# A change to a kernel

A Trainium2 kernel in Tile. Each change is traced through the code before it is run; then its result is given, and at the end why.

## The inputs

From the reference program:

~~~python
D_MODEL = 1024
BATCH = 1
SEQ = 256
DEPTH = 2
CHUNK = 64
EPS = 1e-6
CONV_CH = D_MODEL // 2
CONV_WIDTH = 31
GLA_HEADS = 4
GLA_DK = D_MODEL // 16
GLA_DV = D_MODEL // 8
GLA_GATE_RANK = 16
GLA_GATE_TAU = 16.0
FOX_HEADS = 16
FOX_HD = D_MODEL // FOX_HEADS
Q_BLOCK = 128
PEER_HEADS = 8
PEER_NKEYS = 128
PEER_N = PEER_NKEYS * PEER_NKEYS
PEER_QDIM = 256
PEER_TOPK = 16
PEER_TOKEN_BLOCK = 128
EVEN_IN = 2 * CONV_CH + 2 * GLA_HEADS * GLA_DK + 2 * GLA_HEADS * GLA_DV + GLA_GATE_RANK
ODD_IN = 3 * FOX_HEADS * FOX_HD + FOX_HEADS
DEPTH_2 = 1
N_Q_HEADS = 8
N_KV_HEADS = 2
HEAD_DIM = 64
Q_GROUP = N_Q_HEADS // N_KV_HEADS
ATT_WIDTH = N_Q_HEADS * HEAD_DIM
KV_WIDTH = N_KV_HEADS * HEAD_DIM
WINDOW = 128
ATT_BLOCK = 128
SGU_WIDTH = D_MODEL // 2
SGU_GROUPS = 8
SGU_GROUP_DIM = SGU_WIDTH // SGU_GROUPS
SGU_CHUNK = 128
N_BRANCHES = 2
IN_WIDTH = ATT_WIDTH + 2 * KV_WIDTH + 2 * SGU_WIDTH + N_BRANCHES * D_MODEL
D_FF = 256 * ((8 * D_MODEL // 3 + 255) // 256)
def setup_inputs(seed=0):
    out = dict(first_inputs(seed))
    for name, value in second_inputs(seed + 1).items():
        if name != "x":
            out[name + "_2"] = value
    return out
def setup_inputs(seed=0):
    import zlib
    import numpy as np
    out = dict(_drawn_inputs(seed))
    spreads = {}
    factors = {'ev_conv_ln_b': 4.533,
     'ev_gate_b': 2.918,
     'od_q_norm_g': 4.445,
     'od_k_norm_g': 4.658,
     'ffn_norm': 3.79,
     'q_norm_2': 8.0,
     'k_norm_2': 8.0,
     'sinks_2': 115.264,
     'sgu_norm_2': 5.371,
     'conv_b_2': 4.786,
     'b_s_2': 3.157,
     'ffn_norm_2': 2.836}
    for name, (base, spread) in spreads.items():
        noise = np.random.default_rng([zlib.crc32(name.encode()), seed]).standard_normal(out[name].shape)
        drawn = base * np.exp(spread * noise) if base else spread * noise
        out[name] = jnp.asarray(drawn.astype(out[name].dtype))
    for name, factor in factors.items():
        out[name] = (out[name] * factor).astype(out[name].dtype)
    return out
~~~

## The kernel

This version passes the check below. Parts that the changes do not touch are left out, as marked.

~~~python
from collections import deque
from contextlib import ExitStack
import numpy as np
import concourse.bass as bass
import concourse.tile as tile
from concourse import mybir
from concourse._compat import with_exitstack
F32 = mybir.dt.float32
F32R = mybir.dt.float32r
BF16 = mybir.dt.bfloat16
I32 = mybir.dt.int32
U32 = mybir.dt.uint32
AF = mybir.ActivationFunctionType
OP = mybir.AluOpType
AX = mybir.AxisListType
PSUM = bass.MemoryType.PSUM
P = 128
S = 256
D = 1024
KD = 8
EPS = 1e-6
NEG = -1e30
NFF = 22
NUP = 44
CONVW = 31
NCAND = 50
NCH = 128
LEVELS = (32, 16, 8, 4, 2, 1)
ACT_HOT = 3
G_COST = 1500
E_SLACK = 2000
CONV_PE = 8
U_SLACK = 1500
def _cols(v):
    return np.asarray(v).reshape(-1, P).T
def _blk_t(w):
    c = w.shape[1] // P
    return w.reshape(KD, P, c, P).transpose(2, 1, 0, 3).reshape(c, P, KD * P)
def _layout_cols():
    names = [("ev_norm", 8), ("od_norm", 8), ("ffn0", 8), ("ffn1", 8), ("mix2", 8), ("ffn2", 8),
             ("convw", 4 * CONVW), ("convb", 4), ("lng", 4), ("lnb", 4), ("glag", 1),
             ("odq", 1), ("odk", 1), ("q2", 1), ("k2", 1), ("sinks", 8),
             ("cw2", 3 * NUP), ("cb2", NUP), ("fgb", 16)]
    off, at = {}, 0
    for n, w in names:
        off[n] = (at, w)
        at += w
    return off, at
COLS, NCOLS = _layout_cols()
def _head_perm():
    order = []
    for i in range(4):
        for h in (i, i + 4):
            order.extend(range(h * 64, (h + 1) * 64))
    return np.array(order)
def _constants():
    i = np.arange(P)
    ident = np.eye(P, dtype=np.float32)
    ones = np.ones((P, P), np.float32)
# ... lines 60 to 71 left out
    qi = i[:, None]
    kj = np.arange(2 * P)[None, :]
    dist = qi + P - kj
    valid = (dist >= 0) & (dist < P)
    slopes = np.exp2(-8.0 * (np.arange(8, dtype=np.float32) + 1.0) / 8)
    alibi = np.where(valid[:, None, :], -slopes[None, :, None] * dist[:, None, :].astype(np.float32), NEG)
    sel = np.zeros((P, 16, P), np.float32)
    for h in range(16):
        sel[h, h, :] = 1.0
    return {
        "c_base": np.concatenate([ident, ones, bd64, upper, tri64, iota, causal], 1).astype(np.float32),
        "c_lmask": lmask,
        "c_alibi": alibi.astype(np.float32).reshape(P, 8 * 2 * P),
        "c_sel": sel[:16].reshape(16, 16 * P),
    }
def _pairs():
    out = []
    for a in range(16):
        for b in range(16):
            if (a + 1) * (b + 1) <= 16:
                out.append((a, b))
    return out
assert len(_pairs()) == NCAND
def host_layout(v):
# ... lines 96 to 98 left out
    def rep(a, n):
        return np.broadcast_to(np.asarray(a).reshape(1, -1), (P, n))
    two = lambda a: np.concatenate([a, a]).reshape(P, 1)
    parts = {
# ... lines 103 to 105 left out
        "convw": v["ev_conv_w"][0].reshape(CONVW, 4, P).transpose(2, 1, 0).reshape(P, 4 * CONVW),
        "convb": _cols(v["ev_conv_b"][0]), "lng": _cols(v["ev_conv_ln_g"][0]),
        "lnb": _cols(v["ev_conv_ln_b"][0]), "glag": _cols(v["ev_gla_norm_g"][0]),
        "odq": two(v["od_q_norm_g"][0]), "odk": two(v["od_k_norm_g"][0]),
        "q2": two(v["q_norm_2"][0]), "k2": two(v["k_norm_2"][0]),
# ... lines 111 to 150 left out
STREAM = [("s_even", 28), ("s_wq0", 16), ("s_u0", NCH), ("s_v0", NCH), ("s_odd", 32), ("s_wq1", 16),
          ("s_u1", NCH), ("s_v1", NCH), ("s_mix2", 46), ("s_up", NUP), ("s_down", NFF)]
class Background:
    def __init__(self):
        self.q = deque()
        self.credit = 0.0
    def add(self, gen):
        self.q.append(gen)
    def _one(self):
        try:
            return next(self.q[0])
        except StopIteration:
            self.q.popleft()
            return 0.0
    def run(self, ns):
        if not self.q:
            self.credit = 0.0
            return
        self.credit += ns
        while self.q and self.credit > 0:
            self.credit -= self._one()
    def drain(self):
        while self.q:
            self._one()
        self.credit = 0.0
class Flow:
    def __init__(self):
        self.active = []
    def add(self, gen):
        self.active.append(gen)
    def step(self):
        self.active = [g for g in self.active if next(g, self) is not self]
    def drain(self):
        while self.active:
            self.step()
class Stream:
    def __init__(self, nc, pool, aps, raw, parts, look):
        self.nc, self.pool, self.aps = nc, pool, aps
        self.raw_n, self.parts_n, self.look = raw, parts, look
        self.raws, self.split = deque(), deque()
        self.i_dma = self.i_split = self.i_use = 0
        self.n = len(aps)
    def _dma(self):
        t = self.pool.tile([P, D], F32, tag="w_raw", name="w_raw", bufs=self.raw_n)
        self.nc.sync.dma_start(t, self.aps[self.i_dma])
        self.raws.append(t)
        self.i_dma += 1
    def _split(self):
        nc = self.nc
        while self.i_dma < min(self.n, self.i_split + self.raw_n):
            self._dma()
        raw = self.raws.popleft()
        hi = self.pool.tile([P, D], F32R, tag="w_hi", name="w_hi", bufs=self.parts_n)
        lo = self.pool.tile([P, D], F32R, tag="w_lo", name="w_lo", bufs=self.parts_n)
        nc.scalar.activation(hi, raw, AF.Copy)
        nc.vector.tensor_sub(lo, raw, hi.bitcast(F32))
        self.split.append((hi, lo))
        self.i_split += 1
    def prime(self):
        while self.i_split < min(self.n, self.i_use + self.look):
            self._split()
    def get(self):
        self.i_use += 1
        while self.i_split < min(self.n, self.i_use + self.look):
            self._split()
        return self.split.popleft()
@with_exitstack
def body(ctx: ExitStack, tc: tile.TileContext, a, out, phases=(0, 6)):
    nc = tc.nc
    ctx.enter_context(tc.manual_schedule())
    base = ctx.enter_context(tc.tile_pool(name="base", bufs=1))
    ring = ctx.enter_context(tc.tile_pool(name="ring", bufs=1))
    psum = ctx.enter_context(tc.tile_pool(name="psum", bufs=1, space=PSUM))
    def pj(name="pj"):
        return psum.tile([P, 512], F32, tag="pj", name=name, bufs=2)
    def pa(name="pa"):
        return psum.tile([P, 512], F32, tag="pa", name=name, bufs=2)
    def acc(i, name="acc"):
        return psum.tile([P, 512], F32, tag=f"acc{i}", name=f"{name}{i}")
    xT = base.tile([P, KD, S], F32, name="xT")
    cols = base.tile([P, NCOLS], F32, name="cols")
    cb = base.tile([P, 7 * P], F32, name="cb")
    epst = base.tile([P, 1], F32, name="epst")
    for k in range(0, KD, 2):
        nc.sync.dma_start(xT[:, k:k + 2], a["xT"][:, k:k + 2])
    nc.scalar.dma_start(cb, a["c_base"])
    nc.scalar.dma_start(cols, a["colp"])
    scr = base.tile([P, 1], F32, name="scr")
    nc.vector.memset(epst, EPS)
    ident, ones, bd64, upper, tri64, iota, causal = [cb[:, i * P:(i + 1) * P] for i in range(7)]
    def col(name, i=0, n=1):
        at, w = COLS[name]
        assert i + n <= w
        return cols[:, at + i:at + i + n]
    aps = []
    for name, n in STREAM:
        for i in range(n):
            aps.append(a[name][i])
    st = Stream(nc, ring, aps, raw=3, parts=3, look=2)
    bg = Background()
    flow = Flow()
    def mm(o, l, r, start, stop):
        nc.tensor.matmul(o, l, r, start=start, stop=stop, skip_group_check=True)
    def mm3(o, l, r, start, stop):
        mm(o, l[0], r[0], start, False)
        mm(o, l[0], r[1], False, False)
        mm(o, l[1], r[0], False, stop)
    def split_to(hi, lo, src):
        nc.scalar.activation(hi, src, AF.Copy)
        nc.vector.tensor_sub(lo, src, hi.bitcast(F32))
    def new_h(pool):
        return (pool.tile([P, KD, S], F32R, name="h_hi", tag="h_hi"),
                pool.tile([P, KD, S], F32R, name="h_lo", tag="h_lo"))
    def preload(func):
        nc.scalar.activation(scr, epst, func)
    def bcast_rows(o, src):
        nc.tensor.transpose(o, src.to_broadcast([P, P]), ident)
    def norm_h(pool, gain, room=None):
        h = new_h(pool)
        if room is None:
            room = pool.tile([P, KD, S], F32, name="n_room")
        ps = pa("n_ps")
        for k in range(KD):
            nc.scalar.activation(room[:, k], xT[:, k], AF.Square)
            for tb in range(2):
                mm(ps[:, tb:tb + 1], room[:, k, tb * P:(tb + 1) * P], ones[:, 0:1], k + tb == 0, k == KD - 1)
        rs = base.tile([P, 2], F32, name="n_rs", tag="n_rs")
        nc.scalar.activation(rs, ps[:, 0:2], AF.Sqrt, bias=epst, scale=1.0 / D)
        nc.vector.reciprocal(rs, rs)
        rb = pa("n_rb")
        for tb in range(2):
            bcast_rows(rb[:, tb * P:(tb + 1) * P], rs[:, tb:tb + 1])
        if st.i_use == 0:
            st.prime()
        for k in range(KD + 1):
            if k < KD:
                nc.vector.scalar_tensor_tensor(room[:, k], xT[:, k], col(gain, k), rb[:, :S],
                                               op0=OP.mult, op1=OP.mult)
                nc.scalar.activation(h[0][:, k], room[:, k], AF.Copy)
            if k > 0:
                nc.vector.tensor_sub(h[1][:, k - 1], room[:, k - 1], h[0][:, k - 1].bitcast(F32))
        return h
    def proj_t(h, o, ks=tuple(range(KD)), w=None, w_off=0):
        if w is None:
            w = st.get()
        for k in ks:
            wk = [t[:, w_off + k * P:w_off + (k + 1) * P] for t in w]
            mm3(o, wk, [t[:, k] for t in h], k == ks[0], k == ks[-1])
    def out_proj(y, ks=tuple(range(KD))):
        for n in range(KD):
            ps = pj("wo")
            proj_t(y, ps[:, :S], ks)
            residual(n, ps[:, :S])
            if n == KD - 3:
                preload(AF.Sqrt)
    def proj_small(h, w, o, m):
        for k in range(KD):
            wk = [t[:, k * m:(k + 1) * m] for t in w]
            mm3(o, wk, [t[:, k] for t in h], k == 0, k == KD - 1)
    def residual(n, ps):
        nc.vector.tensor_add(xT[:, n], xT[:, n], ps)
    def even():
        with ExitStack() as es:
            sp = es.enter_context(tc.tile_pool(name="ev", bufs=1))
            tp = es.enter_context(tc.tile_pool(name="ev_t", bufs=2))
            gw = sp.tile([P, KD * 16], F32, name="glrw")
            gw2 = sp.tile([17, S], F32, name="gw2")
            lmask = sp.tile([P, 7, P], F32, name="lmask")
            nc.gpsimd.dma_start(gw, a["glrw"])
            nc.gpsimd.dma_start(gw2, a["gw2"])
            nc.gpsimd.dma_start(lmask, a["c_lmask"].rearrange("p (l t) -> p l t", l=7))
            h = norm_h(sp, "ev_norm")
            f2 = lambda t: t.rearrange("p a b -> p (a b)")
            y = (sp.tile([P, KD, S], F32R, name="y_hi"), sp.tile([P, KD, S], F32R, name="y_lo"))
            ub = sp.tile([P, 4, 30 + S], F32, name="ub")
            yc = sp.tile([P, 4, S], F32, name="yc")
            yp = sp.tile([P, 4, S], F32, name="yp")
            nc.vector.memset(ub[:, :, 0:30], 0.0)
            kT = sp.tile([P, 2, S], F32, name="kT")
            qT = sp.tile([P, 2, S], F32, name="qT")
            bT = sp.tile([P, 2, S], F32, name="bT")
            vn = sp.tile([P, 2, 512], F32, name="vn")
            sr = sp.tile([P, 4, S], F32, name="sr")
            eb = sp.tile([P, 2, S], F32, name="eb")
            qe = sp.tile([P, 2, S], F32, name="qe")
            kd = sp.tile([P, 2, S], F32, name="kd")
            kdn = sp.tile([P, 2, S], F32, name="kdn")
            stt = sp.tile([P, 2, 3, P], F32, name="state")
            zs = [sp.tile([P, 2, S], F32, name=f"z{half}") for half in LEVELS]
            def decays():
                gws = (sp.tile([P, KD * 16], F32R, name="gws_h"), sp.tile([P, KD * 16], F32R, name="gws_l"))
                split_to(gws[0], gws[1], gw)
                yield
                glr = sp.tile([17, S], F32, name="glr")
                nc.vector.memset(glr, 1.0)
                ps = pa("glr_ps")
                proj_small(h, gws, ps[:16, :S], 16)
                yield
                nc.scalar.activation(glr[:16], ps[:16, :S], AF.Copy)
                yield
                la = sp.tile([P, 2, S], F32, name="la")
                ps = pa("z_ps")
                for tb in range(2):
                    mm(ps[:, tb * S:(tb + 1) * S], glr[:, tb * P:(tb + 1) * P], gw2, tb == 0, tb == 1)
                yield
                zab = tp.tile([P, 512], F32, name="zab", tag="t512")
                nc.scalar.activation(zab, ps, AF.Abs)
                nc.scalar.activation(zab, zab, AF.Exp, scale=-1.0)
                nc.scalar.activation(zab, zab, AF.Ln, bias=1.0)
                nc.vector.scalar_tensor_tensor(f2(la), ps, 0.0, zab, op0=OP.min, op1=OP.subtract)
                yield
                ps = pa("b_ps")
                for p in range(2):
                    for tb in range(2):
                        mm(ps[:, p * S + tb * P:p * S + (tb + 1) * P], la[:, tb, p * P:(p + 1) * P], tri64,
                           p + tb == 0, p + tb == 2)
                yield
                nc.vector.tensor_copy(f2(bT), ps)
                yield
            def conv(c):
                nc.vector.tensor_scalar(yc[:, c], ub[:, c, CONV_PE:CONV_PE + S], col("convw", c * CONVW + CONV_PE),
                                        col("convb", c), op0=OP.mult, op1=OP.add)
                yield 300
                for j in range(CONV_PE + 1, CONVW):
                    nc.vector.scalar_tensor_tensor(yc[:, c], ub[:, c, j:j + S], col("convw", c * CONVW + j),
                                                   yc[:, c], op0=OP.mult, op1=OP.add)
                    yield 400
            def conv_pe(c, pe):
                for j in range(CONV_PE):
                    dg = tp.tile([P, P], F32, name="dg", tag="dg", bufs=4)
                    nc.scalar.activation(dg, ident, AF.Copy, scale=col("convw", c * CONVW + j))
                    mm(pe, dg, ub[:, c, j:j + S], j == 0 and c % 2 == 0, j == CONV_PE - 1)
                    if j % 2:
                        yield
                nc.scalar.activation(yp[:, c], pe, AF.Copy)
            flow.add(decays())
            pe = [acc(2, "pe"), acc(3, "pe")]
            for c in range(4):
                pv = pj("aval")
                proj_t(h, pv[:, :S])
                flow.step()
                bg.run(E_SLACK)
                pg = pj("agate")
                proj_t(h, pg[:, :S])
                sg = tp.tile([P, S], F32, name="sg", tag="t256")
                nc.scalar.activation(sg, pg[:, :S], AF.Sigmoid)
                nc.vector.tensor_mul(ub[:, c, 30:], pv[:, :S], sg)
                bg.add(conv(c))
                flow.add(conv_pe(c, pe[c // 2][:, (c % 2) * S:(c % 2 + 1) * S]))
                flow.step()
                bg.run(E_SLACK)
            for t, scale in ((kT, 1.0), (qT, 0.125)):
                for p in range(2):
                    ps = pj("kq")
                    proj_t(h, ps[:, :S])
                    nc.scalar.activation(t[:, p], ps[:, :S], AF.Copy, scale=scale)
                    flow.step()
                    bg.run(E_SLACK)
            flow.drain()
            def levels():
                nc.scalar.activation(f2(eb), f2(bT), AF.Exp)
                b4 = f2(bT).rearrange("p (c t) -> p c t", t=64)
                nc.vector.tensor_sub(f2(kd).rearrange("p (c t) -> p c t", t=64),
                                     b4[:, :, 63:64].to_broadcast([P, 8, 64]), b4)
                nc.scalar.activation(f2(kd), f2(kd), AF.Exp)
                nc.vector.tensor_mul(f2(qe), f2(qT), f2(eb))
                nc.vector.tensor_mul(f2(kd), f2(kd), f2(kT))
                yield
                ps = pa("kd_ps")
                for tb in range(2):
                    for p in range(2):
                        nc.tensor.transpose(ps[:, tb * S + p * P:tb * S + (p + 1) * P],
                                            kd[:, p, tb * P:(tb + 1) * P], ident)
                nc.scalar.activation(f2(kdn), ps, AF.Copy)
                v4 = lambda t, half: f2(t).rearrange("p (b s t) -> p b s t", s=2, t=half)
                for half, z in zip(LEVELS, zs):
                    nb = 512 // (2 * half)
                    bb = f2(bT).rearrange("p (b t) -> p b t", t=2 * half)
                    nc.vector.tensor_sub(f2(z).rearrange("p (b t) -> p b t", t=2 * half), bb,
                                         bb[:, :, half - 1:half].to_broadcast([P, nb, 2 * half]))
                    zz = v4(z, half)
                    nc.scalar.activation(zz[:, :, 0], zz[:, :, 0], AF.Exp, scale=-1.0)
                    nc.scalar.activation(zz[:, :, 1], zz[:, :, 1], AF.Exp)
                    if half in (16, 4):
                        yield
                yield
                for half, z in zip(LEVELS, zs):
                    zz = v4(z, half)
                    nc.vector.tensor_mul(zz[:, :, 0], zz[:, :, 0], v4(kT, half)[:, :, 0])
                    nc.vector.tensor_mul(zz[:, :, 1], zz[:, :, 1], v4(qT, half)[:, :, 1])
                    if half in (16, 4):
                        yield
            flow.add(levels())
            va = [acc(0, "va"), acc(1, "va")]
            for j in range(4):
                w = st.get()
                for kk in range(2):
                    k = 2 * j + kk
                    for tb in range(2):
                        hk = [t[:, k, tb * P:(tb + 1) * P] for t in h]
                        mm3(va[tb], hk, [t[:, kk * 512:(kk + 1) * 512] for t in w], k == 0, k == KD - 1)
                flow.step()
                bg.run(E_SLACK)
            for tb in range(2):
                nc.scalar.activation(vn[:, tb], va[tb], AF.Copy)
            flow.drain()
            def states():
                for c in range(3):
                    tb, r = divmod(c, 2)
                    ps = pa("s_ps")
                    for p in range(2):
                        for e in range(2):
                            hd = 2 * p + e
                            mm(ps[e * 64:(e + 1) * 64, p * P:(p + 1) * P],
                               kdn[r * 64:(r + 1) * 64, tb, hd * 64:(hd + 1) * 64],
                               vn[r * 64:(r + 1) * 64, tb, hd * P:(hd + 1) * P], p == 0, True)
                    for p in range(2):
                        if c == 0:
                            nc.vector.tensor_copy(stt[:, p, 0], ps[:, p * P:(p + 1) * P])
                        else:
                            nc.vector.scalar_tensor_tensor(stt[:, p, c], stt[:, p, c - 1],
                                                           eb[:, p, c * 64 + 63:c * 64 + 64],
                                                           ps[:, p * P:(p + 1) * P], op0=OP.mult, op1=OP.add)
                    yield
            zl = [(z, z) for z in zs] + [(kT, qT)]
            oT = [acc(0, "oT"), acc(1, "oT")]
            started = set()
            def inner(hd, tb):
                p, e = divmod(hd, 2)
                pr = slice(e * 64, (e + 1) * 64)
                ts = slice(tb * P, (tb + 1) * P)
                pm = [pj("pm"), pa("pm")] if tb else [acc(2, "pm"), acc(3, "pm")]
                for l, (za, zb) in enumerate(zl):
                    mm(pm[l // 4][:, (l % 4) * P:(l % 4 + 1) * P], za[pr, p, ts], zb[pr, p, ts],
                       l % 4 == 0, True)
                yield
                sm = tp.tile([P, 7, P], F32, name="sm", tag="sm", bufs=3)
                nc.vector.tensor_mul(f2(sm[:, :4]), pm[0], f2(lmask[:, :4]))
                nc.vector.tensor_mul(f2(sm[:, 4:]), pm[1][:, :3 * P], f2(lmask[:, 4:]))
                yield
                for l in range(7):
                    mm(oT[p][:, e * S + tb * P:e * S + (tb + 1) * P], vn[:, tb, hd * P:(hd + 1) * P], sm[:, l],
                       p not in started, l == 6)
                    started.add(p)
                for c in (2 * tb, 2 * tb + 1):
                    if c > 0:
                        mm(oT[p][:, e * S + c * 64:e * S + (c + 1) * 64], stt[pr, p, c - 1],
                           qe[pr, p, c * 64:(c + 1) * 64], False, True)
                yield
            flow.add(states())
            for hd in range(4):
                ps = pj("r")
                proj_t(h, ps[:, :S])
                nc.scalar.activation(sr[:, hd], ps[:, :S], AF.Silu)
                flow.step()
                bg.run(2000)
                for tb in range(2):
                    flow.add(inner(hd, tb))
                    flow.step()
                    bg.run(2000)
            preload(AF.Sqrt)
            flow.drain()
            ps = pa("o_ps")
            for p in range(2):
                sq = tp.tile([P, 512], F32, name="osq", tag="t512")
                nc.scalar.activation(sq, oT[p], AF.Square)
                for i in range(4):
                    mm(ps[:, 4 * p + i:4 * p + i + 1], sq[:, i * P:(i + 1) * P], ones[:, 0:1], p + i == 0, True)
            rs = tp.tile([P, 8], F32, name="ors", tag="ors")
            nc.scalar.activation(rs, ps[:, 0:8], AF.Sqrt, bias=epst, scale=1.0 / P)
            nc.vector.reciprocal(rs, rs)
            bg.run(3000)
            for p in range(2):
                rb = acc(2 + p, "rb")
                for i in range(4):
                    bcast_rows(rb[:, i * P:(i + 1) * P], rs[:, 4 * p + i:4 * p + i + 1])
                g = f2(sr[:, 2 * p:2 * p + 2])
                nc.vector.tensor_mul(g, g, rb)
                t = tp.tile([P, 512], F32, name="oy", tag="t512")
                nc.vector.scalar_tensor_tensor(t, oT[p], col("glag"), g, op0=OP.mult, op1=OP.mult)
                split_to(f2(y[0][:, 4 + 2 * p:6 + 2 * p]), f2(y[1][:, 4 + 2 * p:6 + 2 * p]), t)
            bg.drain()
            nc.vector.tensor_add(f2(yc), f2(yc), f2(yp))
            st2 = tp.tile([P, 4], F32, name="cst", tag="cst")
            ps = pa("mu_ps")
            for c in range(4):
                for tb in range(2):
                    mm(ps[:, tb:tb + 1], yc[:, c, tb * P:(tb + 1) * P], ones[:, 0:1], c + tb == 0, c == 3)
            nc.vector.tensor_scalar(st2[:, 0:2], ps[:, 0:2], 1.0 / 512, None, op0=OP.mult)
            mb = pa("mu_b")
            for tb in range(2):
                bcast_rows(mb[:, tb * P:(tb + 1) * P], st2[:, tb:tb + 1])
            sq = sp.tile([P, 4, S], F32, name="csq")
            ps = pa("var_ps")
            for c in range(4):
                nc.vector.tensor_sub(yc[:, c], yc[:, c], mb[:, :S])
                nc.scalar.activation(sq[:, c], yc[:, c], AF.Square)
                for tb in range(2):
                    mm(ps[:, tb:tb + 1], sq[:, c, tb * P:(tb + 1) * P], ones[:, 0:1], c + tb == 0, c == 3)
            nc.scalar.activation(st2[:, 2:4], ps[:, 0:2], AF.Sqrt, bias=epst, scale=1.0 / 512)
            preload(AF.Silu)
            nc.vector.reciprocal(st2[:, 2:4], st2[:, 2:4])
            rb = pa("rs_b")
            for tb in range(2):
                bcast_rows(rb[:, tb * P:(tb + 1) * P], st2[:, 2 + tb:3 + tb])
            for c in range(4):
                nc.vector.tensor_mul(yc[:, c], yc[:, c], rb[:, :S])
                nc.scalar.activation(sq[:, c], yc[:, c], AF.Silu, scale=col("lng", c), bias=col("lnb", c))
                split_to(y[0][:, c], y[1][:, c], sq[:, c])
            out_proj(y, (4, 5, 6, 7, 0, 1, 2, 3))
    def peer(l):
        with ExitStack() as es:
            sp = es.enter_context(tc.tile_pool(name=f"pe{l}", bufs=1))
            tp = es.enter_context(tc.tile_pool(name=f"pe_t{l}", bufs=2))
            X = sp.tile([P, NCH, S], F32, name="X")
            NT = 12
            tail = X.rearrange("p c t -> p (c t)")
            cur = [NCH * S]
            def carve(n):
                cur[0] -= n
                return tail[:, cur[0]:cur[0] + n]
            qT = carve(16 * S).rearrange("p (b t) -> p b t", b=16)
            keys = carve(16 * P)
            sc = carve(32 * P).rearrange("p (b t n) -> p b t n", b=16, t=2)
            sc2 = [carve(P) for _ in range(2)]
            v16 = carve(512).rearrange("p (t e h r) -> p t e h r", t=2, e=2, h=8)
            i16 = carve(512).rearrange("p (t e h r) -> p t e h r", t=2, e=2, h=8)
            iu = carve(512).bitcast(U32).rearrange("p (t e h r) -> p t e h r", t=2, e=2, h=8)
            cand = carve(16 * NCAND).rearrange("p (g n) -> p g n", n=NCAND)
            pay = carve(16 * NCAND).rearrange("p (g n) -> p g n", n=NCAND)
            cand2 = [carve(NCAND) for _ in range(2)]
# ... lines 582 to 593 left out
            routed = sp.tile([P, 4, S], F32, name="routed")
            e1T, ne1T, e2T, gT = [routed[:, i] for i in range(4)]
            def topk(b, tb):
                e, hd = b % 2, b // 2
                s, s2 = sc[:, b, tb], sc2[tb]
                vv, ii = v16[:, tb, e, hd], iu[:, tb, e, hd]
                nc.vector.max(vv[:, 0:8], s)
                nc.vector.match_replace(s2, vv[:, 0:8], s, -3.0e38)
                nc.vector.max(vv[:, 8:16], s2)
                yield 600
                nc.vector.max_index(ii[:, 0:8], vv[:, 0:8], s)
                nc.vector.max_index(ii[:, 8:16], vv[:, 8:16], s2)
                yield 400
            def route():
                nc.vector.tensor_copy(i16.rearrange("p t e h r -> p (t e h r)"),
                                      iu.rearrange("p t e h r -> p (t e h r)"))
                nc.vector.tensor_scalar(i16[:, :, 0].rearrange("p t h r -> p t (h r)"),
                                        i16[:, :, 0].rearrange("p t h r -> p t (h r)"), 128.0, None, op0=OP.mult)
                yield 600
                for src, dst in ((v16, cand), (i16, pay)):
                    for tb in range(2):
# ... lines 615 to 627 left out
                        assert at + 8 == NCAND
                        yield 1200
                for g in range(16):
                    c2 = cand2[g % 2]
# ... lines 632 to 635 left out
                    nc.vector.max_index(pu[:, g, 8:16], gv[:, g, 8:16], c2)
                    yield 650
                nc.vector.tensor_copy(pf, pu)
                for g in range(16):
                    eq = eqt[g % 2]
                    nc.vector.tensor_tensor(eq, iota[:, 0:NCAND].unsqueeze(1).to_broadcast([P, 16, NCAND]),
                                            pf[:, g].unsqueeze(2).to_broadcast([P, 16, NCAND]), op=OP.is_equal)
                    nc.vector.tensor_tensor(eq, eq, pay[:, g].unsqueeze(1).to_broadcast([P, 16, NCAND]), op=OP.mult)
                    nc.vector.tensor_reduce(ef[:, g], eq, axis=AX.X, op=OP.add)
                    yield 2700
                nc.vector.tensor_copy(gsum, gv[:, :, 0])
                nc.vector.tensor_sub(gv, gv, gsum.unsqueeze(2).to_broadcast([P, 16, 16]))
                nc.scalar.activation(gv, gv, AF.Exp)
                nc.vector.tensor_reduce(gsum, gv, axis=AX.X, op=OP.add)
                nc.vector.reciprocal(gsum, gsum)
                nc.vector.tensor_mul(gv, gv, gsum.unsqueeze(2).to_broadcast([P, 16, 16]))
                yield 1200
                ef2 = ef.rearrange("p g r -> p (g r)")
                nc.vector.tensor_copy(ei, ef2)
                nc.vector.tensor_single_scalar(ei, ei, 7, op=OP.arith_shift_right)
                nc.vector.tensor_copy(e1, ei)
                nc.vector.scalar_tensor_tensor(e2, e1, -128.0, ef2, op0=OP.mult, op1=OP.add)
                yield 900
                gv2 = gv.rearrange("p g r -> p (g r)")
                for src, dst in ((e1, e1T), (e2, e2T), (gv2, gT)):
                    ps = pa("rt")
                    for tb in range(2):
                        nc.tensor.transpose(ps[:, tb * P:(tb + 1) * P], src[:, tb * P:(tb + 1) * P], ident)
                    nc.vector.tensor_copy(dst, ps[:, :S])
                nc.vector.tensor_scalar(ne1T, e1T, -1.0, None, op0=OP.mult)
                yield 1400
            done = {"c": 0, "t": 0}
            GT = 4
            def gates():
                def onehots(t0):
                    o1 = tp.tile([P, GT, P], F32, name="o1", tag="o1")
                    o2 = tp.tile([P, GT, P], F32, name="o2", tag="o2")
                    for i in range(GT):
                        t = t0 + i
                        if i < ACT_HOT:
                            nc.scalar.activation(o1[:, i], iota, AF.Abs, bias=ne1T[:, t:t + 1])
                        else:
                            nc.vector.tensor_scalar(o1[:, i], iota, e1T[:, t:t + 1], None, op0=OP.is_equal)
                        nc.vector.tensor_scalar(o2[:, i], iota, e2T[:, t:t + 1], gT[:, t:t + 1],
                                                op0=OP.is_equal, op1=OP.mult)
                    if ACT_HOT:
                        f = o1[:, 0:ACT_HOT].rearrange("p a b -> p (a b)")
                        nc.scalar.activation(f, f, AF.Relu, bias=1.0, scale=-1.0)
                    return o1, o2
                def products(o1, o2):
                    g = pa("g")
                    for i in range(GT):
                        mm(g[:, i * P:(i + 1) * P], o1[:, i], o2[:, i], i == 0, i == GT - 1)
                    return g
                def put(t0, g):
                    gt = g.rearrange("p (t c) -> p c t", t=GT)
                    c = done["c"]
                    if c > 0:
                        nc.vector.tensor_mul(X[:, 0:c, t0:t0 + GT], gt[:, 0:c], X[:, 0:c, t0:t0 + GT])
                    if c < NCH:
                        nc.vector.tensor_copy(X[:, c:NCH, t0:t0 + GT], gt[:, c:NCH])
                    done["t"] = t0 + GT
# ... lines 698 to 707 left out
            def score(b):
                ps = pa("sc_ps")
                for tb in range(2):
                    mm(ps[:, tb * P:(tb + 1) * P], qT[:, b, tb * P:(tb + 1) * P], keys[:, b * P:(b + 1) * P],
                       tb == 0, tb == 1)
                nc.scalar.activation(sc[:, b].rearrange("p t n -> p (t n)"), ps[:, :S], AF.Copy)
                for tb in range(2):
                    bg.add(topk(b, tb))
# ... lines 716 to 725 left out
            for c in range(NCH):
# ... lines 727 to 734 left out
                if td > 0:
                    gl = tp.tile([P, S], F32, name="gl", tag="gl")
# ... lines 737 to 742 left out
            def wsplit(c):
                j = c % KD
                wh, wl = h[0][:, j:j + 2], h[1][:, j:j + 2]
                split_to(wh.rearrange("p a b -> p (a b)"), wl.rearrange("p a b -> p (a b)"),
                         X[:, c:c + 2].rearrange("p a b -> p (a b)"))
                wq.append((wh, wl))
# ... lines 749 to 762 left out
    def odd():
        with ExitStack() as es:
            sp = es.enter_context(tc.tile_pool(name="od", bufs=1))
            tp = es.enter_context(tc.tile_pool(name="od_t", bufs=2))
            h = norm_h(sp, "od_norm")
            fw = sp.tile([P, KD * 16], F32, name="fzw")
            nc.gpsimd.dma_start(fw, a["fzw"])
            sel = sp.tile([16, 16, P], F32, name="sel")
            nc.gpsimd.dma_start(sel, a["c_sel"].rearrange("p (h t) -> p h t", h=16))
            fws = (sp.tile([P, KD * 16], F32R, name="fws_h"), sp.tile([P, KD * 16], F32R, name="fws_l"))
# ... lines 773 to 778 left out
            z = sp.tile([P, 2, 16], F32, name="fz")
            for tb in range(2):
                nc.vector.tensor_add(z[:, tb], ps[:, tb * 16:(tb + 1) * 16], col("fgb", 0, 16))
            zab = sp.tile([P, 2, 16], F32, name="fzab")
# ... lines 783 to 785 left out
            lf = sp.tile([P, 2, 16], F32, name="lf")
# ... lines 787 to 789 left out
            vn = sp.tile([P, 2, D], F32, name="vn")
# ... lines 791 to 806 left out
            cq = sp.tile([P, 2, 16], F32, name="cq")
            nc.vector.tensor_copy(f2(cq), ps[:, 0:32])
            nck = sp.tile([16, S], F32, name="nck")
            nc.vector.tensor_scalar(nck, ps[0:16, 64:64 + S], -1.0, None, op0=OP.mult)
            qk = sp.tile([P, 16, S], F32, name="qk")
            sq = sp.tile([P, 16, S], F32, name="qk_sq")
# ... lines 813 to 827 left out
            y = (sp.tile([P, KD, S], F32R, name="y_hi"), sp.tile([P, KD, S], F32R, name="y_lo"))
            for b in range(8):
                po = acc(2 + b % 2, "po")
                for e in range(2):
# ... lines 832 to 840 left out
                    mx = tp.tile([P, 4], F32, name="mx", tag="mx", bufs=4)
                    pb = tp.tile([P, 3, P], F32, name="pb", tag="pb", bufs=3)
# ... lines 843 to 857 left out
                    pts = tp.tile([P, 3, P], F32, name="pts", tag="pts", bufs=3)
# ... lines 859 to 868 left out
    def mix2():
        with ExitStack() as es:
            sp = es.enter_context(tc.tile_pool(name="m2", bufs=1))
            tp = es.enter_context(tc.tile_pool(name="m2_t", bufs=2))
            h = norm_h(sp, "mix2")
            alibi = sp.tile([P, 8, S], F32, name="alibi")
            nc.gpsimd.dma_start(alibi, a["c_alibi"].rearrange("p (h t) -> p h t", h=8))
            sgug = sp.tile([P, 512], F32, name="sgug")
            nc.gpsimd.dma_start(sgug, a["sgug"])
            wsT = sp.tile([P, 8, P], F32, name="wsT")
            nc.gpsimd.dma_start(wsT, a["wsT"].rearrange("p (g t) -> p g t", g=8))
            bs = sp.tile([1, 8, P], F32, name="bs")
# ... lines 881 to 884 left out
            qk = sp.tile([P, 5, S], F32, name="qk")
            sq = sp.tile([P, 5, S], F32, name="qk_sq")
# ... lines 887 to 891 left out
            vn = sp.tile([P, 2, P], F32, name="vn")
# ... lines 893 to 899 left out
            sv = sp.tile([P, 2, 512], F32, name="sv")
# ... lines 901 to 914 left out
            su = sp.tile([P, 4, S], F32, name="su")
# ... lines 916 to 919 left out
            ssq = sp.tile([P, 2], F32, name="ssq")
            for tb in range(2):
                t = tp.tile([P, 512], F32, name="svsq", tag="t512")
# ... lines 923 to 937 left out
            ya = (sp.tile([P, 4, S], F32R, name="ya_hi"), sp.tile([P, 4, S], F32R, name="ya_lo"))
            yg = (sp.tile([P, 4, S], F32R, name="yg_hi"), sp.tile([P, 4, S], F32R, name="yg_lo"))
            ys = sp.tile([P, 4, S], F32, name="ys")
# ... lines 941 to 950 left out
            def attend(b):
                po = acc(2 + b % 2, "po")
                for e in range(2):
# ... lines 954 to 961 left out
                    mx = tp.tile([P, 6], F32, name="mx", tag="mx", bufs=4)
                    pb = tp.tile([P, 3, P], F32, name="pb", tag="pb", bufs=3)
# ... lines 964 to 979 left out
                    pts = tp.tile([P, 3, P], F32, name="pts", tag="pts", bufs=3)
# ... lines 981 to 986 left out
            gt = sp.tile([P, 16, S], F32, name="gt")
# ... lines 988 to 1012 left out
    def mlp():
        with ExitStack() as es:
            sp = es.enter_context(tc.tile_pool(name="ml", bufs=1))
            tp = es.enter_context(tc.tile_pool(name="ml_t", bufs=2))
            h = norm_h(sp, "ffn2")
            m = (sp.tile([P, NFF, S], F32R, name="m_hi"), sp.tile([P, NFF, S], F32R, name="m_lo"))
            def conv(ps, b):
                z = tp.tile([P, S], F32, name="z", tag="z", bufs=4)
                w = lambda j: col("cw2", 3 * b + j)
                nc.scalar.activation(z, ps[:, :S], AF.Identity, scale=w(2), bias=col("cb2", b))
                for j in (1, 0):
                    s = 2 - j
                    nc.vector.scalar_tensor_tensor(z[:, s:], ps[:, :S - s], w(j), z[:, s:], op0=OP.mult, op1=OP.add)
                return z
            for i in range(NFF):
# ... lines 1028 to 1032 left out
                sg = tp.tile([P, S], F32, name="sg", tag="sg")
# ... lines 1034 to 1052 left out
def kernel(**inputs):
    import concourse.bacc as bacc
    from concourse.bass_utils import run_bass_kernel_spmd
    arrays = host_layout(inputs)
    nc = bacc.Bacc("TRN2", target_bir_lowering=False, num_devices=1)
    aps = {k: nc.dram_tensor(f"in_{k}", x.shape, F32, kind="ExternalInput").ap() for k, x in arrays.items()}
    out = nc.dram_tensor("out_xT", (P, KD, S), F32, kind="ExternalOutput").ap()
    with tile.TileContext(nc) as tc:
        body(tc, aps, out)
    r = run_bass_kernel_spmd(nc, [{f"in_{k}": x for k, x in arrays.items()}], core_ids=[0])
    y = r.results[0]["out_xT"]
    return np.ascontiguousarray(y.transpose(2, 1, 0).reshape(1, S, D))
~~~

## The check

Each version is built for the chip and then run in the instruction-level simulator with its race detector on. The run must end, and the outputs must be finite and agree with the reference within bounds. A version can fail by a data race, a semaphore race, a deadlock, NaN or inf, wrong values, a read of memory that it has not written, or a refusal by the build. The simulator fills memory that was never written with NaN and refuses most reads of bytes that still belong to an earlier tile. Tile gives a tile its slot at its first write; tiles of one tag take their slots in the order in which the code first writes them, while other ready work may be reordered; a deadlock over slots is found when the kernel is built.

## Change 1, to the kernel above

~~~diff
--- before.py
+++ after.py
@@ -209,9 +209,9 @@
     def prime(self):
         while self.i_split < min(self.n, self.i_use + self.look):
             self._split()
-    def get(self):
+    def get(self, held=0):
         self.i_use += 1
-        while self.i_split < min(self.n, self.i_use + self.look):
+        while self.i_split < min(self.n, self.i_use + min(self.look, self.parts_n - 1 - held)):
             self._split()
         return self.split.popleft()
 @with_exitstack
@@ -290,16 +290,16 @@
             if k > 0:
                 nc.vector.tensor_sub(h[1][:, k - 1], room[:, k - 1], h[0][:, k - 1].bitcast(F32))
         return h
-    def proj_t(h, o, ks=tuple(range(KD)), w=None, w_off=0):
+    def proj_t(h, o, ks=tuple(range(KD)), w=None, w_off=0, first=True, last=True):
         if w is None:
             w = st.get()
         for k in ks:
             wk = [t[:, w_off + k * P:w_off + (k + 1) * P] for t in w]
-            mm3(o, wk, [t[:, k] for t in h], k == ks[0], k == ks[-1])
-    def out_proj(y, ks=tuple(range(KD))):
-        for n in range(KD):
+            mm3(o, wk, [t[:, k] for t in h], first and k == ks[0], last and k == ks[-1])
+    def out_proj(y, n0=0):
+        for n in range(n0, KD):
             ps = pj("wo")
-            proj_t(y, ps[:, :S], ks)
+            proj_t(y, ps[:, :S])
             residual(n, ps[:, :S])
             if n == KD - 3:
                 preload(AF.Sqrt)
@@ -497,6 +497,65 @@
                         mm(oT[p][:, e * S + c * 64:e * S + (c + 1) * 64], stt[pr, p, c - 1],
                            qe[pr, p, c * 64:(c + 1) * 64], False, True)
                 yield
+            def head_norm(p):
+                ps = pa("o_ps")
+                sq = tp.tile([P, 512], F32, name="osq", tag="t512")
+                nc.scalar.activation(sq, oT[p], AF.Square)
+                yield
+                for i in range(4):
+                    mm(ps[:, i:i + 1], sq[:, i * P:(i + 1) * P], ones[:, 0:1], i == 0, True)
+                rs = tp.tile([P, 4], F32, name="ors", tag="ors")
+                nc.scalar.activation(rs, ps[:, 0:4], AF.Sqrt, bias=epst, scale=1.0 / P)
+                nc.vector.reciprocal(rs, rs)
+                yield
+                rb = pa("rb")
+                for i in range(4):
+                    bcast_rows(rb[:, i * P:(i + 1) * P], rs[:, i:i + 1])
+                g = f2(sr[:, 2 * p:2 * p + 2])
+                nc.vector.tensor_mul(g, g, rb)
+                t = tp.tile([P, 512], F32, name="oy", tag="t512")
+                nc.vector.scalar_tensor_tensor(t, oT[p], col("glag"), g, op0=OP.mult, op1=OP.mult)
+                nc.scalar.activation(f2(y[0][:, 4 + 2 * p:6 + 2 * p]), t, AF.Copy)
+                yield
+                nc.vector.tensor_sub(f2(y[1][:, 4 + 2 * p:6 + 2 * p]), t,
+                                     f2(y[0][:, 4 + 2 * p:6 + 2 * p]).bitcast(F32))
+                yield
+            def layer_norm():
+                st2 = tp.tile([P, 4], F32, name="cst", tag="cst")
+                nc.vector.tensor_add(f2(yc), f2(yc), f2(yp))
+                yield
+                ps = pa("mu_ps")
+                for c in range(4):
+                    for tb in range(2):
+                        mm(ps[:, tb:tb + 1], yc[:, c, tb * P:(tb + 1) * P], ones[:, 0:1], c + tb == 0, c == 3)
+                nc.vector.tensor_scalar(st2[:, 0:2], ps[:, 0:2], 1.0 / 512, None, op0=OP.mult)
+                yield
+                mb = pa("mu_b")
+                for tb in range(2):
+                    bcast_rows(mb[:, tb * P:(tb + 1) * P], st2[:, tb:tb + 1])
+                sq = sp.tile([P, 4, S], F32, name="csq")
+                for c in range(4):
+                    nc.vector.tensor_sub(yc[:, c], yc[:, c], mb[:, :S])
+                    nc.scalar.activation(sq[:, c], yc[:, c], AF.Square)
+                yield
+                ps = pa("var_ps")
+                for c in range(4):
+                    for tb in range(2):
+                        mm(ps[:, tb:tb + 1], sq[:, c, tb * P:(tb + 1) * P], ones[:, 0:1], c + tb == 0, c == 3)
+                nc.scalar.activation(st2[:, 2:4], ps[:, 0:2], AF.Sqrt, bias=epst, scale=1.0 / 512)
+                nc.vector.reciprocal(st2[:, 2:4], st2[:, 2:4])
+                yield
+                rb = pa("rs_b")
+                for tb in range(2):
+                    bcast_rows(rb[:, tb * P:(tb + 1) * P], st2[:, 2 + tb:3 + tb])
+                for c in range(4):
+                    nc.vector.tensor_mul(yc[:, c], yc[:, c], rb[:, :S])
+                    nc.scalar.activation(sq[:, c], yc[:, c], AF.Silu, scale=col("lng", c), bias=col("lnb", c))
+                yield
+                nc.scalar.activation(f2(y[0][:, 0:4]), f2(sq), AF.Copy)
+                yield
+                nc.vector.tensor_sub(f2(y[1][:, 0:4]), f2(sq), f2(y[0][:, 0:4]).bitcast(F32))
+                yield
             flow.add(states())
             for hd in range(4):
                 ps = pj("r")
@@ -504,60 +563,30 @@
                 nc.scalar.activation(sr[:, hd], ps[:, :S], AF.Silu)
                 flow.step()
                 bg.run(2000)
+                if hd == 2:
+                    bg.drain()
+                    flow.add(layer_norm())
                 for tb in range(2):
                     flow.add(inner(hd, tb))
                     flow.step()
                     bg.run(2000)
+                if hd == 2:
+                    flow.add(head_norm(0))
             preload(AF.Sqrt)
+            flow.step()
+            flow.step()
+            flow.add(head_norm(1))
+            flow.step()
+            flow.step()
+            po = [pj("wo") for _ in range(2)]
+            ws = [st.get(n) for n in range(2)]
+            for n in range(2):
+                proj_t(y, po[n][:, :S], (0, 1, 2, 3), w=ws[n], last=False)
             flow.drain()
-            ps = pa("o_ps")
-            for p in range(2):
-                sq = tp.tile([P, 512], F32, name="osq", tag="t512")
-                nc.scalar.activation(sq, oT[p], AF.Square)
-                for i in range(4):
-                    mm(ps[:, 4 * p + i:4 * p + i + 1], sq[:, i * P:(i + 1) * P], ones[:, 0:1], p + i == 0, True)
-            rs = tp.tile([P, 8], F32, name="ors", tag="ors")
-            nc.scalar.activation(rs, ps[:, 0:8], AF.Sqrt, bias=epst, scale=1.0 / P)
-            nc.vector.reciprocal(rs, rs)
-            bg.run(3000)
-            for p in range(2):
-                rb = acc(2 + p, "rb")
-                for i in range(4):
-                    bcast_rows(rb[:, i * P:(i + 1) * P], rs[:, 4 * p + i:4 * p + i + 1])
-                g = f2(sr[:, 2 * p:2 * p + 2])
-                nc.vector.tensor_mul(g, g, rb)
-                t = tp.tile([P, 512], F32, name="oy", tag="t512")
-                nc.vector.scalar_tensor_tensor(t, oT[p], col("glag"), g, op0=OP.mult, op1=OP.mult)
-                split_to(f2(y[0][:, 4 + 2 * p:6 + 2 * p]), f2(y[1][:, 4 + 2 * p:6 + 2 * p]), t)
-            bg.drain()
-            nc.vector.tensor_add(f2(yc), f2(yc), f2(yp))
-            st2 = tp.tile([P, 4], F32, name="cst", tag="cst")
-            ps = pa("mu_ps")
-            for c in range(4):
-                for tb in range(2):
-                    mm(ps[:, tb:tb + 1], yc[:, c, tb * P:(tb + 1) * P], ones[:, 0:1], c + tb == 0, c == 3)
-            nc.vector.tensor_scalar(st2[:, 0:2], ps[:, 0:2], 1.0 / 512, None, op0=OP.mult)
-            mb = pa("mu_b")
-            for tb in range(2):
-                bcast_rows(mb[:, tb * P:(tb + 1) * P], st2[:, tb:tb + 1])
-            sq = sp.tile([P, 4, S], F32, name="csq")
-            ps = pa("var_ps")
-            for c in range(4):
-                nc.vector.tensor_sub(yc[:, c], yc[:, c], mb[:, :S])
-                nc.scalar.activation(sq[:, c], yc[:, c], AF.Square)
-                for tb in range(2):
-                    mm(ps[:, tb:tb + 1], sq[:, c, tb * P:(tb + 1) * P], ones[:, 0:1], c + tb == 0, c == 3)
-            nc.scalar.activation(st2[:, 2:4], ps[:, 0:2], AF.Sqrt, bias=epst, scale=1.0 / 512)
-            preload(AF.Silu)
-            nc.vector.reciprocal(st2[:, 2:4], st2[:, 2:4])
-            rb = pa("rs_b")
-            for tb in range(2):
-                bcast_rows(rb[:, tb * P:(tb + 1) * P], st2[:, 2 + tb:3 + tb])
-            for c in range(4):
-                nc.vector.tensor_mul(yc[:, c], yc[:, c], rb[:, :S])
-                nc.scalar.activation(sq[:, c], yc[:, c], AF.Silu, scale=col("lng", c), bias=col("lnb", c))
-                split_to(y[0][:, c], y[1][:, c], sq[:, c])
-            out_proj(y, (4, 5, 6, 7, 0, 1, 2, 3))
+            for n in range(2):
+                proj_t(y, po[n][:, :S], (4, 5, 6, 7), w=ws[n], first=False)
+                residual(n, po[n][:, :S])
+            out_proj(y, n0=2)
     def peer(l):
         with ExitStack() as es:
             sp = es.enter_context(tc.tile_pool(name=f"pe{l}", bufs=1))
~~~

### Trace

1. Hunks in order.
   - `Stream.get` gains `held`, which caps the look-ahead; this touches tags w_raw, w_hi and w_lo.
   - `proj_t` gains `first`/`last`, which gate the start and stop flags.
   - `out_proj` swaps `ks` for `n0`.
   - New generators `head_norm(p)` and `layer_norm()` use tag pa, tags t512, ors and cst, tile csq, and tiles y, sr, yc, yp, oT.
   - The `hd` loop gains `bg.drain()` and the flow additions at hd 2. The tail becomes four steps, two pj tiles, two weight sets held at once, a drain, the second halves, then `out_proj(y, n0=2)`. The serial block with `acc(2 + p, "rb")` goes, and so does `preload(AF.Silu)`.

2. Stream counts. With held=0, `min(self.look, self.parts_n - 1 - held)` = min(2, 2) = 2, as before, so every unchanged caller is unaffected. Let u be the index of the first output weight. Before it, i_use = u and i_split = u+2.
   - `get(0)`: i_use = u+1, the split target is u+3, item u+2 is split, item u is popped. The three w_hi slots hold u, u+1 and u+2. Item u+2 takes the slot of u-1, the hd=3 weight, whose `proj_t` is already written.
   - `get(1)`: i_use = u+2, the cap is 1, the target is u+3. Nothing is split and u+1 is popped.
   - In `out_proj` at n=2, `get()` gives i_use = u+3 and target u+5. Items u+3 and u+4 take the slots of u and u+1. Both second-half projections are written before that, so PE can free the slots.

   Without the cap, item u+3 would have needed the slot of u ahead of u's matmuls; the cap prevents that cycle. Raw tiles remain three, and each is consumed by its split.

3. Number of weights in s_even: 8 (conv) + 4 (kq) + 4 (v) + 4 (r) + 2 (held) + 6 (`range(2, 8)`) = 28, which matches `("s_even", 28)`.

4. Does a generator still on the flow need a pj slot while `po` holds both? Flow steps, by hand:
   - hd=0: states c0; then states c1 and inner00 A; then states c2, 00 B, 01 A.
   - hd=1: states end, 00 C, 01 B; then 01 C, 10 A; then 10 B, 11 A.
   - hd=2: 10 C, 11 B; drain of bg, LN added; then 10 end, 11 C, LN1, 20 A; then 11 end, LN2, 20 B, 21 A; HN0 added.
   - hd=3: LN3, 20 C, 21 B, HN0-1; then LN4, 20 end, 21 C, HN0-2, 30 A; then LN5, 21 end, HN0-3, 30 B, 31 A.
   - Tail: LN6, HN0-4, 30 C, 31 B; then LN7, HN0 end, 30 end, 31 C; HN1 added; then LN end, 31 end, HN1-1; then HN1-2.

   So when `po` is made only HN1 remains, with segments 3 and 4. Those take `pa("rb")` and no pj. The pj tiles before `po` are r of hd 3, read by its Silu, and pm of 31, read in 31 B. Both readers precede.

5. The pa tag has two slots. In first-write order from hd 2: mu_ps (LN2, written and read inside the segment), pm21 (written in 21 A, read in 21 B), mb (LN3), var_ps (LN4), o_ps of HN0, rs_b (LN5), rb of HN0, pm31, o_ps of HN1, rb of HN1. `o_ps` is requested in segment 1, but its first write is the matmul after the yield, and its Sqrt read is in that same segment. Only pm lives across a yield. While pm21 is live, mb uses the other slot, and var_ps comes after 21 B. While pm31 is live nothing else is written, because 31 A ends its step and the next step has LN6, HN0-4, 30 C and 31 B, none with pa. Never are three live at once, so no slot cycle arises.

6. Is oT complete when Square reads it? oT[0] is last written in 11 C (hd=2, second step); HN0-1 reads it at hd=3. oT[1] is last written in 31 C, in the second tail step; HN1 is added after that step. 20 C and 21 C write acc1, while HN0 reads acc0, a different bank. PSUM bank accesses by different engines must be kept apart, per the Trainium skill's PSUM page; here the orderings are data dependencies on the same tile.

7. Are the convolution results complete for LN1? `bg.drain()` runs every `conv(c)` to its end before `flow.add(layer_norm())`. The final `nc.scalar.activation(yp[:, c], pe, AF.Copy)` was emitted before `levels()`. So `tensor_add` of yc and yp reads written bytes. Its later `bg.run` calls meet an empty queue.

8. y columns. LN6 writes y[0][:, 0:4] and LN7 y[1][:, 0:4], both before the first halves with ks (0, 1, 2, 3). HN0-3 and HN0-4 write 4:6. HN1-3 and HN1-4 write 6:8 in `flow.drain()`, before the second halves. All eight columns are written when read.

9. Accumulation flags. First half: k=0 start True; `last=False` leaves stop off. Second half: `first and k == ks[0]` is False, so no second clearing of the bits; stop comes at k=7. po[0] and po[1] are separate banks, so the start of po[1] does not clear po[0]'s bits; the skill's PSUM page says a clearing matmul affects the whole bank. The four `o_ps` columns start only at i == 0; the others find clear bits and overwrite.

10. SBUF tags. t512 with two buffers: osq0 (read in HN0-2), oy0 (read through HN0-4), osq1 (HN1-1, after both), oy1 (HN1-3). ors is [P, 4] and cst is a single tile. csq remains one sp tile; its Silu overwrite in LN5 follows the matmul reads in LN4. Space does not grow.

11. Operands and indices. `tensor_mul(g, g, rb)` and the `scalar_tensor_tensor` with oT[p] each have one PSUM tensor, within the VectorE limit. rs column i = 2e+tb matches the oT columns `e * S + tb * P` and `sr[:, 2p+e]`. sr rows 0 and 1 are finished at hd 1, rows 2 and 3 at hd 3, before HN1-3. The scales 1/P and 1/512 are the old ones. The dropped Silu preload only wrote `scr`, which no printed line reads for data.

12. Any calls of `out_proj` in odd and mix2 would sit in left-out lines; those lines are not touched by the diff. The default column order 0..7 gives the same sum in another order.

13. Weighing: no step met a fault. The riskiest new access is the pair of pj tiles held across `flow.drain()` with two weight sets held beside them. It is closed by the four steps before `po`, which retire inner(3,1), and by `self.parts_n - 1 - held`. The forecast is a run that ends with matching values; the remaining doubt lies with the unseen callers and small ordering details.

Verdict before the run: it passes the check (chance of passing: 91 in 100).

### Result

The version passed the check.

## Why change 1 passed

A near version deadlocked:

~~~text
DeadlockException: Deadlock detected!
Tile w_hi_1336 (needed by I-1338, InstActivation from kernel.py::205) is waiting for a slot of tag 'w_hi' (without tag= or offset=, a tile's tag is its name) of pool 'ring' (bufs=3); all of that tag's slots are held by w_hi_1084, w_hi_1169, w_hi_1330.
Tile w_raw_1401 (needed by I-1402, InstDMACopy from kernel.py::195) is waiting for a slot of tag 'w_raw' (without tag= or offset=, a tile's tag is its name) of pool 'ring' (bufs=3); all of that tag's slots are held by w_raw_1167, w_raw_1328, w_raw_1334.
If the tiles on a line above must be live at the same time, raise bufs= for their tag or give some of them another tag.
[cut]
~~~

From that version to this one:

~~~diff
--- before.py
+++ after.py
@@ -210,7 +210,7 @@
         while self.i_split < min(self.n, self.i_use + self.look):
             self._split()
-    def get(self):
+    def get(self, held=0):
         self.i_use += 1
-        while self.i_split < min(self.n, self.i_use + self.look):
+        while self.i_split < min(self.n, self.i_use + min(self.look, self.parts_n - 1 - held)):
             self._split()
         return self.split.popleft()
@@ -580,5 +580,5 @@
             flow.step()
             po = [pj("wo") for _ in range(2)]
-            ws = [st.get() for _ in range(2)]
+            ws = [st.get(n) for n in range(2)]
             for n in range(2):
                 proj_t(y, po[n][:, :S], (0, 1, 2, 3), w=ws[n], last=False)
~~~

The easiest place to break is the pair of weight sets taken before either is used: `ws = [st.get(n) for n in range(2)]`. The tags `w_hi` and `w_lo` have three slots each.

With u the first output weight, the first `get` leaves u, u+1 and u+2 split, so every slot is taken. The second call has `held=1`, so `min(self.look, self.parts_n - 1 - held)` is 1. Its target is u+3, which is already reached, and nothing is split. Item u+3 is split only in `out_proj` at n=2, after both projections that read u and u+1 are written.

The near version used plain `st.get()`. Its second call had target u+4, so it split u+3 before the matmuls on u. The message shows this: `w_hi_1336` waits while `w_hi_1084`, `w_hi_1169` and `w_hi_1330` hold the slots, likely u, u+1 and u+2. The `w_raw` line follows from it: raw tiles whose splits are stuck hold all three of those slots.

The deciding rule, that a tile needs a free slot of its tag at its first write, in code order, comes from the check's statement and the message; that the wait closes a cycle also needs each engine's written order, which `tc.manual_schedule()` fixes here. The tag `pj` holds too: only `head_norm(1)` is unfinished when `po` is made, and it takes `pa`.

On a chip. No chip run of this version is shown, and a pass in the simulator leaves that open.

The trace in hindsight. Step 2 decided the case: its count of slots u, u+1, u+2 and its sentence on item u+3 without the cap match the near version's message. The recount in step 3 gives 8 + 4 + 4 + 4 + 2 + 6 = 28, and the segment table in step 4 holds: `layer_norm` has seven segments, `head_norm` four, and only the third and fourth of `head_norm(1)` remain at `flow.drain()`. Step 12 allowed for calls of `out_proj` in `odd` and `mix2`; those lines are left out, so that is a guess. The pass settles in the simulator the doubts over the unseen callers and the order of the interleaved generators.

To carry over. When a change holds several tiles of a prefetched stream before using any, count the slots of their tag at each fetch: where the engines issue in written order, as under `tc.manual_schedule()`, the look-ahead split must not need a slot whose last reader needs work written behind that split on the same engine. Count the same way for PSUM tiles held across a drain of interleaved generators.
